# A change to a kernel

A Trainium2 kernel in raw Bass for eight cores. Each change is traced through the code before it is run; then its result is given, and at the end why.

## The inputs

From the reference program:

~~~python
D_MODEL = 2048
BATCH = 4
SEQ = 2048
DEPTH = 1
SSM_WIDTH = D_MODEL // 2
SSM_GROUP = 16
SSM_GROUPS = SSM_WIDTH // SSM_GROUP
SSM_STATE = 64
DT_MIN = 0.001
DT_MAX = 0.1
POOL_WIDTH = D_MODEL // 2
POOL_WINDOWS = (2, 4, 8, 16)
POOL_GROUP = POOL_WIDTH // len(POOL_WINDOWS)
N_BRANCH = 2
IN_WIDTH = SSM_WIDTH + POOL_WIDTH + N_BRANCH * D_MODEL
D_FF = 4 * D_MODEL
N_MOD = 6
LN_EPS = 1e-5
ALPHA = (2.0 * DEPTH) ** 0.25
BETA = (8.0 * DEPTH) ** -0.25
def setup_inputs(seed: int = 0) -> dict:
    key = jax.random.key(seed)
    ks = jax.random.split(key, 26)
    f32 = jnp.float32
    L = DEPTH
    def nrm(k, shape, scale):
        return jax.random.normal(k, shape, f32) * scale
    n_idx = jnp.arange(SSM_STATE, dtype=f32)
    return {
        'x': nrm(ks[0], (BATCH, SEQ, D_MODEL), 1.0),
        'c': nrm(ks[1], (BATCH, D_MODEL), 1.0),
        'w_ada': nrm(ks[2], (L, D_MODEL, N_MOD * D_MODEL), 0.5 * D_MODEL ** -0.5),
        'b_ada': nrm(ks[3], (L, N_MOD * D_MODEL), 0.02),
        'w_in': nrm(ks[4], (L, D_MODEL, IN_WIDTH), D_MODEL ** -0.5),
        'lam_re': -0.5 + nrm(ks[5], (L, SSM_GROUPS, SSM_STATE), 0.01),
        'lam_im': math.pi * n_idx + nrm(ks[6], (L, SSM_GROUPS, SSM_STATE), 0.01),
        'log_dt': jax.random.uniform(ks[7], (L, SSM_GROUPS), f32,
                                     math.log(DT_MIN), math.log(DT_MAX)),
        'ssm_b_re': nrm(ks[8], (L, SSM_GROUPS, SSM_STATE, SSM_GROUP), (2.0 * SSM_GROUP) ** -0.5),
        'ssm_b_im': nrm(ks[9], (L, SSM_GROUPS, SSM_STATE, SSM_GROUP), (2.0 * SSM_GROUP) ** -0.5),
        'ssm_c_re': nrm(ks[10], (L, SSM_GROUPS, SSM_GROUP, SSM_STATE), (2.0 * SSM_STATE) ** -0.5),
        'ssm_c_im': nrm(ks[11], (L, SSM_GROUPS, SSM_GROUP, SSM_STATE), (2.0 * SSM_STATE) ** -0.5),
        'ssm_d': nrm(ks[12], (L, SSM_WIDTH), 1.0),
        'w_glu_val': nrm(ks[13], (L, SSM_WIDTH, D_MODEL), BETA * SSM_WIDTH ** -0.5),
        'w_glu_gate': nrm(ks[14], (L, SSM_WIDTH, D_MODEL), SSM_WIDTH ** -0.5),
        'w_pool': nrm(ks[15], (L, len(POOL_WINDOWS), POOL_GROUP, POOL_GROUP), POOL_GROUP ** -0.5),
        'pool_scale': 1.0 + nrm(ks[16], (L, POOL_WIDTH), 0.1),
        'w_pool_out': nrm(ks[17], (L, POOL_WIDTH, D_MODEL), BETA * POOL_WIDTH ** -0.5),
        'w_out': nrm(ks[18], (L, D_MODEL, D_MODEL), BETA * D_MODEL ** -0.5),
        'ln1_g': 1.0 + nrm(ks[19], (L, D_MODEL), 0.02),
        'ln1_b': nrm(ks[20], (L, D_MODEL), 0.02),
        'w_ff1': nrm(ks[21], (L, D_MODEL, D_FF), D_MODEL ** -0.5),
        'w_ff2': nrm(ks[22], (L, D_FF, D_MODEL), BETA * D_FF ** -0.5),
        'ln2_g': 1.0 + nrm(ks[23], (L, D_MODEL), 0.02),
        'ln2_b': nrm(ks[24], (L, D_MODEL), 0.02),
    }
~~~

## The kernel

This version passes the check below. Parts that the changes do not touch are left out, as marked.

~~~python
import numpy as np
from contextlib import ExitStack
import concourse.bass as bass
import concourse.mybir as mybir
from concourse.bass_utils import run_bass_kernel_spmd
F32 = mybir.dt.float32
BF16 = mybir.dt.bfloat16
I32 = mybir.dt.int32
ALU = mybir.AluOpType
AF = mybir.ActivationFunctionType
AX = mybir.AxisListType
D = 2048
T = 1024
DFF = 8192
KB = 1024
ALPHA = float(2.0 ** 0.25)
EPS = 1e-5
TWO_PI = float(2.0 * np.pi)
SIN_SCALE = TWO_PI * 0.9999995
GELU_C = 1.5957691216057308
HALF_PI = float(np.pi / 2)
# ... lines 22 to 37 left out
def ff2_order(qd):
    return last_ff2_order() if qd == 3 else [(nb, j) for nb in range(4) for j in range(8)]
class Psum:
    def __init__(self):
# ... lines 42 to 49 stand in the diff
def psum_plan():
    p = Psum()
    p.claim("c")
    p.claim("lam")
    for i in range(4):
# ... lines 55 to 65 stand in the diff
                p.claim("trp", j, q)
        if j:
            for n2 in range(2):
# ... lines 69 to 84 left out
        for g2 in range(2):
# ... lines 86 to 174 left out
def build():
# ... lines 176 to 206 left out
    maskT_d = din("maskT", [128, 128])
    kvec_d = din("kvec", [128, 8])
# ... lines 209 to 214 left out
    with es:
        def sb(shape, dtype, name):
            return es.enter_context(nc.sbuf_tensor("s_" + name, list(shape), dtype))
        def sem(name):
            return es.enter_context(nc.semaphore(name))
        bank = [es.enter_context(nc.psum_tensor("bank%d" % i, [128, 512], F32)) for i in range(8)]
        ARENA = sb([128, 196 * 512], BF16, "arena")
        identf = sb([128, 128], F32, "identf")
        identb = sb([128, 128], BF16, "identb")
        flag = sb([128, 1], F32, "flag")
        crep = sb([128, 16, 128], BF16, "crep")
        modA = sb([128, 4, 16], F32, "modA")
        bcol = sb([128, 4, 16], F32, "bcol")
        sc1p = sb([128, 16], F32, "sc1p")
        G2 = sb([128, 16], F32, "G2")
# ... lines 230 to 235 stand in the diff
        xinit = sb([128, 2, 32], F32, "xinit")
        stat = sb([128, 2, 4, 6], F32, "stat")
        mv = sb([128, 8, 2], F32, "mv")
        rstd = sb([128, 8], F32, "rstd")
        nmr = sb([128, 8], F32, "nmr")
        sdv = sb([128, 8], F32, "sdv")
        bada = [sb([128, 512], F32, "bada%d" % i) for i in range(2)]
        bank_full = [sem("bank_full%d" % i) for i in range(8)]
        bank_free = [sem("bank_free%d" % i) for i in range(8)]
        c_ld = sem("c_ld")
        lam_ld = sem("lam_ld")
        bc_ld = [sem("bc_ld%d" % i) for i in range(4)]
        vec_ld = sem("vec_ld")
# ... lines 249 to 255 stand in the diff
        ln2_ld = sem("ln2_ld")
        out_st = sem("out_st")
        dve_step = sem("dve_step")
        small_rdy = sem("small_rdy")
# ... lines 260 to 270 stand in the diff
        std_rdy = sem("std_rdy")
        nbf_rdy = sem("nbf_rdy")
        xnmr_rdy = sem("xnmr_rdy")
# ... lines 274 to 292 left out
        def at_kb(off, n, dt):
            v = ARENA[:, off // 2:(off + n) // 2]
            return v.bitcast(dt) if dt != BF16 else v
        BIG, RB = 64 * KB, 152 * KB
        def carve(base, off, n, dt):
            return at_kb(base + off, n, dt)
        def fb(b):
            return bank[b][:]
        def bb(b):
            return bank[b].bitcast(BF16)[:]
        wb = [at_kb(o * KB, 16 * KB, BF16).rearrange("p (a b) -> p a b", a=16) for o in (0, 16, 168, 32, 128)]
        HTf = at_kb(32 * KB, 32 * KB, BF16)
        HT = HTf.rearrange("p (a b) -> p a b", a=16)
        small_f = lambda off, n: carve(BIG, off, n, F32)
        cT = small_f(0, 64)
        lll = small_f(128, 384)
# ... lines 309 to 315 stand in the diff
        LT = [small_f(16 * KB + 1024 * i, 1024).rearrange("p (g k) -> p g k", g=32) for i in range(8)]
        kang, kdec, msin, mcos, mag, magn, LTs, LTc = LT
        vst = [small_f(32 * KB + 512 * i, 512) for i in range(4)]
# ... lines 319 to 325 stand in the diff
        lamA = [carve(RB, 32 * KB + 512 * i, 512, F32) for i in range(3)]
        ld2 = carve(RB, 32 * KB + 1536, 8, F32)
        HT32 = HTf.bitcast(F32)
        T1 = carve(RB, 0, 2 * KB, F32).rearrange("p (g h) -> p g h", g=32)
        T2 = carve(RB, 2 * KB, 2 * KB, F32).rearrange("p (g h) -> p g h", g=32)
# ... lines 331 to 337 stand in the diff
        Cimn = carve(BIG, 80 * KB, 8 * KB, BF16).rearrange("p (g n) -> p g n", g=32)
        TC = carve(RB, 0, 16 * KB, F32).rearrange("p (g c) -> p g c", g=32)
# ... lines 340 to 363 stand in the diff
        upT = carve(BIG, 40 * KB, 33280, F32).rearrange("p (k j c) -> p k j c", k=8, j=8)
        pA = carve(BIG, 73 * KB, 4160, F32).rearrange("p (j c) -> p j c", j=8)
        pB = carve(BIG, 78 * KB, 4160, F32).rearrange("p (j c) -> p j c", j=8)
        rct = carve(BIG, 83 * KB, 4096, F32).rearrange("p (j c) -> p j c", j=8)
        pooledT = carve(RB, 0, 16 * KB, BF16).rearrange("p (k n) -> p k n", k=8)
        qsT = carve(BIG, 16 * KB, 16 * KB, BF16).rearrange("p (k n) -> p k n", k=8)
        merged = at_kb(128 * KB, 32 * KB, BF16).rearrange("p (j m c) -> p j m c", j=8, m=16)
        tmpA = at_kb(96 * KB, 16 * KB, F32).rearrange("p (m n) -> p m n", m=4)
        tmpB = at_kb(112 * KB, 16 * KB, F32).rearrange("p (m n) -> p m n", m=4)
        gate = [at_kb(160 * KB, 2 * KB, F32), at_kb(162 * KB, 2 * KB, F32)]
        mg1 = [at_kb((186 + 2 * i) * KB, 2 * KB, F32) for i in range(4)]
        mg2 = [at_kb(o * KB, 2 * KB, F32) for o in (164, 166, 184, 194)]
        xres = at_kb(64 * KB, 64 * KB, F32).rearrange("p (j d) -> p j d", j=8)
# ... lines 377 to 384 left out
        xpv = x_prev.rearrange("(c j) d -> c j d", j=8)
        xov = x_own.rearrange("(c j) d -> c j d", j=8)
        outv = out_d.rearrange("(c j) d -> c j d", j=8)
        def full(e, *key):
            b, n = at[key]
            e.wait_ge(bank_full[b], n + 1)
            return b
        def evicted(e, *keys):
            most = {}
            for key in keys:
                b, n = at[key]
                most[b] = max(most.get(b, 0), n + 1)
            for b in sorted(most):
                e.wait_ge(bank_free[b], most[b])
# ... lines 399 to 404 left out
        def pe_program(t):
            def claim(*key):
                b, n = at[key]
                if n:
                    t.wait_ge(bank_free[b], n)
                return b
            def group(key, n, lhs, rhs, cols=512):
# ... lines 412 to 414 left out
                i.then_inc(bank_full[b], 1)
# ... lines 416 to 419 left out
            def tr32(b, col0, in_ap, npart):
                return t.transpose(out=fb(b)[:, col0:col0 + npart], in_=in_ap, identity=identf[0:npart, 0:npart])
            def ada_columns(*name):
                w = weights(*name)
                b = claim(*name)
                for m in range(4):
                    for kc in range(16):
                        i = t.matmul(fb(b)[:, m:m + 1], lhsT=w[:, kc, m * 128:(m + 1) * 128], rhs=crep[:, kc, 0:1], start=(kc == 0), stop=(kc == 15))
                i.then_inc(bank_full[b], 1)
            def ada_row(*name):
                w = weights(*name)
                group(name, 16, lambda kc: crep[:, kc, :], lambda kc: w[:, kc, :])
# ... lines 432 to 438 stand in the diff
            t.wait_ge(small_rdy, 1)
            tr32(b, 64, lamA[2][0:32, :], 32).then_inc(bank_full[b], 1)
            for s in range(4):
# ... lines 442 to 449 left out
                i.then_inc(bank_full[b], 1)
            b = claim("vec")
            t.wait_ge(vec_ld, 16 * 6)
            tr32(b, 16, vst[1][0:16, :], 16)
            tr32(b, 32, vst[2][0:16, :], 16)
            tr32(b, 48, vst[3][0:8, :], 8)
            tr32(b, 128, bst[0:64, :], 64)
# ... lines 457 to 490 stand in the diff
                    for kk in range(16 // q):
                        kc = 16 // q * h + kk
                        i = t.transpose(out=bb(b)[:, kk * 128:(kk + 1) * 128], in_=src[:, kc * 128:(kc + 1) * 128], identity=identb[:])
                    i.then_inc(bank_full[b], 1)
            def u_rows(kind, j, h, w):
                for n2 in range(2):
                    group((kind, j, n2), 16, lambda kc: h[:, kc, :], lambda kc: w[n2][:, kc, :])
            def scan_in(kind, b8, U, tm):
                if b8 == 0:
                    evicted(t, *[("up" if kind == "p" else "uo", j, n2) for j in range(8) for n2 in range(2)])
                b = claim("ug" + kind, b8)
                for gi in range(8):
                    i = t.transpose(out=bb(b)[:, gi * 128:(gi + 1) * 128], in_=U[:, 8 * b8 + gi].rearrange("p i h -> p (i h)"), identity=identb[:])
                i.then_inc(bank_full[b], 1)
                evicted(t, ("ug" + kind, b8))
                for ri in range(2):
# ... lines 507 to 511 left out
                    i.then_inc(bank_full[b], 1)
            wu = [weights("wu", 0), weights("wu", 1)]
            for j in range(9):
                if j < 8:
                    t.wait_ge(nbf_rdy, j + 1)
# ... lines 517 to 524 left out
            for j in range(9):
                if j < 8:
                    t.wait_ge(nbf_rdy, 8 + j + 1)
# ... lines 528 to 532 left out
            for b8 in range(8):
                scan_in("o", b8, Uown, to)
                for g2 in range(2):
                    pr = slice(64 * g2, 64 * g2 + 64)
                    b = claim("xc", b8, g2)
                    t.wait_ge(x_rdy, b8 + 1)
                    for gi in range(4):
                        cols = slice(gi * 128, (gi + 1) * 128)
                        t.matmul(fb(b)[:, cols], lhsT=to.xre[pr, gi, :], rhs=Cre[pr, 4 * b8 + gi, :], start=True, stop=False)
                        i = t.matmul(fb(b)[:, cols], lhsT=to.xim[pr, gi, :], rhs=Cimn[pr, 4 * b8 + gi, :], start=False, stop=True)
                    i.then_inc(bank_full[b], 1)
# ... lines 544 to 546 left out
                    i.then_inc(bank_full[b], 1)
# ... lines 548 to 556 left out
                i.then_inc(bank_full[b], 1)
# ... lines 558 to 567 left out
            for gi in range(4):
                t.wait_ge(pooled_rdy, 2 * gi + 2)
# ... lines 570 to 597 left out
            def w_out_group(nb, j):
# ... lines 599 to 604 left out
                i.then_inc(bank_full[b], 1)
# ... lines 606 to 616 left out
            for qd in range(4):
# ... lines 618 to 625 left out
                for n, (nb, j) in enumerate(ff2_order(qd)):
# ... lines 627 to 632 left out
                    i.then_inc(bank_full[b], 1)
        def act_program(s):
            def trig(k, needs, **kw):
                if needs:
                    s.wait_ge(arg_rdy, needs)
                s.activation(**kw).then_inc(trig_rdy, 1)
            def small(out, in_, sem_):
                s.dma_start(out=out, in_=in_, allow_slow_non_contiguous=True).then_inc(sem_, 16)
# ... lines 641 to 647 left out
            small(bst[0:32, :], b_ada[0, 0:2 * D].rearrange("(r p) -> r p", p=128), vec_ld)
            small(bst[32:64, :], b_ada[0, 3 * D:5 * D].rearrange("(r p) -> r p", p=128), vec_ld)
            b = full(s, "c")
            s.activation(out=cact, in_=fb(b)[:, 0:16], func=AF.Silu).then_inc(bank_free[b], 1)
# ... lines 652 to 655 left out
            evicted(s, ("lam",))
            trig(0, 0, out=dt_t, in_=ldt, func=AF.Exp)
            trig(1, 1, out=m8[:], in_=a_t, func=AF.Exp, scale=8.0)
            trig(2, 2, out=magn, in_=kdec, func=AF.Exp, scale=-1.0)
            trig(3, 2, out=mag, in_=kdec, func=AF.Exp)
# ... lines 661 to 683 stand in the diff
                s.activation(out=sdv[:, j:j + 1], in_=mv[:, j, 1:2], func=AF.Sqrt, bias=EPS).then_inc(std_rdy, 1)
            def evict_transposes(kind, j, dst, scale, bias):
                for q in (0, 2):
                    b = full(s, kind, j, q)
                    for kk in range(4):
                        kc = 4 * q + kk
                        i = s.activation(out=dst(kc), in_=bb(b)[:, kk * 128:(kk + 1) * 128], func=AF.Identity, scale=scale[:, kc:kc + 1], bias=bias[:, kc:kc + 1])
                    i.then_inc(bank_free[b], 1)
            def modulated(kind, j, dst):
                b = full(s, kind, j, 0)
                for kc in range(8):
                    i = s.activation(out=dst(kc), in_=bb(b)[:, kc * 128:(kc + 1) * 128], func=AF.Identity, scale=sc1p[:, kc:kc + 1], bias=modA[:, 0, kc:kc + 1])
                i.then_inc(bank_free[b], 1)
            def normal(k, kind):
                j = k % 8
# ... lines 699 to 705 stand in the diff
            def evict_ug(kind, b8, tm):
                b = full(s, "ug" + kind, b8)
                if kind == "p" and b8:
# ... lines 709 to 711 left out
                s.activation(out=tm.ug.rearrange("p g c -> p (g c)"), in_=bb(b), func=AF.Copy).then_inc(bank_free[b], 1)
# ... lines 713 to 747 left out
            for b8 in range(8):
                evict_ug("o", b8, to)
                for g2 in range(2):
# ... lines 751 to 755 left out
                    s.activation(out=tmpC, in_=fb(b), func=AF.Copy).then_inc(bank_free[b], 1)
                    evicted(s, ("xc", b8, g2))
                    s.activation(out=sqb, in_=to.ysb, func=AF.Square).then_inc(sq_rdy, 1)
                    s.wait_ge(garg_rdy, q + 1)
                    s.activation(out=to.sg, in_=sqb, func=AF.Sigmoid, scale=GELU_C).then_inc(gsig_rdy, 1)
                b = full(s, "z", b8)
                s.activation(out=zT[:, b8, :], in_=bb(b), func=AF.Copy).then_inc(bank_free[b], 1)
            stage_end(s, 3, act_end)
            for k8 in range(8):
                for half in range(2):
                    b = full(s, "uq", k8, half)
                    s.activation(out=upT[:, k8, 4 * half:4 * half + 4, 2:130], in_=fb(b).rearrange("p (j c) -> p j c", j=4), func=AF.Copy).then_inc(bank_free[b], 1)
            for k8 in range(8):
                for half in range(2):
                    b = full(s, "pw", k8, half)
                    s.activation(out=qsT[:, k8, half * 512:(half + 1) * 512], in_=fb(b), func=AF.Identity, scale=pscale[:, k8:k8 + 1]).then_inc(bank_free[b], 1)
            def sigmoid(i, *key):
                b = full(s, *key)
                s.activation(out=gate[i % 2], in_=fb(b), func=AF.Sigmoid).then_inc(bank_free[b], 1)
            for mb in range(4):
# ... lines 776 to 789 left out
                for i in range(8):
                    b = full(s, "po", mb, i)
                    s.activation(out=tmpB[:, i // 2, (i % 2) * 512:(i % 2 + 1) * 512], in_=fb(b), func=AF.Copy).then_inc(bank_free[b], 1)
# ... lines 793 to 798 left out
            def normalise(j):
# ... lines 800 to 803 left out
                s.activation(out=nb2[j % 2], in_=xres[:, j, :], func=AF.Identity, scale=rstd[:, j:j + 1], bias=nmr[:, j:j + 1]).then_inc(norm_rdy, 1)
# ... lines 805 to 811 left out
            for qd in range(4):
                for i, (f, half) in enumerate(ff1_order(qd)):
# ... lines 814 to 817 left out
                    s.activation(out=rl[n % 2], in_=fb(b), func=AF.Relu).then_inc(bank_free[b], 1)
# ... lines 819 to 823 left out
            for j in range(8):
                deviation(24 + j)
                s.wait_ge(fshift_rdy, j + 1)
                s.activation(out=xres[:, j, :], in_=xres[:, j, :], func=AF.Identity, scale=rstd[:, j:j + 1], bias=nmr[:, j:j + 1]).then_inc(fact_rdy, 1)
        def dve_program(v):
# ... lines 829 to 834 left out
            def ada_columns_add(row, k, *name):
                b = full(v, *name)
                i = v.tensor_tensor(out=modA[:, row, 4 * k:4 * k + 4], in0=fb(b)[:, 0:4], in1=bcol[:, row, 4 * k:4 * k + 4], op=ALU.add)
                i.then_inc(bank_free[b], 1)
            def ada_row_add(n, dst, *name):
                b = full(v, *name)
                v.wait_ge(bada_ld[n % 2], 16 * (n // 2 + 1))
                v.tensor_tensor(out=dst, in0=fb(b), in1=bada[n % 2][:], op=ALU.add).then_inc(bank_free[b], 1)
            def dv(i):
                step(i)
# ... lines 845 to 851 stand in the diff
                v.tensor_copy(out=HT32[0:32, n * 2048:(n + 1) * 2048].rearrange("q (h g p) -> q h g p", h=16, g=2),
                              in_=bcA[n][0:32, :].rearrange("q (g p h) -> q h g p", g=2, p=64)).then_inc(permb_rdy, 1)
            b = full(v, "lam")
            v.tensor_copy(out=lll, in_=fb(b)[:, 0:96]).then_inc(bank_free[b], 1)
            evicted(v, ("c",))
            v.tensor_copy(out=crep[:], in_=cact.unsqueeze(2).broadcast_to([128, 16, 128])).then_inc(crep_rdy, 1)
            v.wait_ge(vec_ld, 16 * 6)
            v.tensor_copy(out=dst_[0:64, :].rearrange("q (i h) -> q i h", i=8), in_=dsm[0:64, :].unsqueeze(1).broadcast_to([64, 8, 16])).then_inc(small_rdy, 1)
            evicted(v, ("lam",))
            v.wait_ge(trig_rdy, 1)
            to_act(v.tensor_tensor(out=a_t, in0=lr, in1=dt_t, op=ALU.mult))
# ... lines 863 to 869 stand in the diff
            dv(v.tensor_tensor(out=kang, in0=b8(thn), in1=kv, op=ALU.mult))
            def less_whole(out, x, tmp, off):
                dv(v.tensor_scalar(out=tmp, in0=x, scalar1=off, scalar2=ROUND, op0=ALU.add, op1=ALU.add))
                to_act(v.scalar_tensor_tensor(out=out, in0=tmp, scalar=ROUND, in1=x, op0=ALU.subtract, op1=ALU.subtract))
            less_whole(msin, kang, msin, 0.0)
            less_whole(mcos, kang, mcos, 0.25)
# ... lines 876 to 881 stand in the diff
            step(v.tensor_tensor(out=tA, in0=lr, in1=lr, op=ALU.mult))
            step(v.tensor_tensor(out=tB, in0=li, in1=li, op=ALU.mult))
            settled()
            dv(v.tensor_tensor(out=den, in0=tA, in1=tB, op=ALU.add))
            dv(v.reciprocal(out=rden, in_=den))
            v.wait_ge(trig_rdy, 6)
# ... lines 888 to 909 left out
            bk16 = lambda a: a.unsqueeze(3).broadcast_to([128, 32, 8, 16])
            bj8 = lambda a: a.unsqueeze(2).broadcast_to([128, 32, 8, 16])
# ... lines 912 to 915 left out
                settled()
                return v.tensor_tensor(out=v4(out), in0=P1, in1=P2, op=op)
            dv(half_product(Rm[0], bb_re, pre, bb_im, pim, ALU.subtract))
# ... lines 919 to 944 stand in the diff
                    i = v.bn_stats(out=stat[:, 0, q, :], in_=rows[:, q * 512:(q + 1) * 512])
                step(i)
                deviation(k, 0)
            def deviation(k, half):
                j = k % 8
                settled()
                v.bn_aggr(out=mv[:, j, :], in_=stat[:, half].rearrange("p a b -> p (a b)")).then_inc(var_rdy, 1)
                v.wait_ge(std_rdy, k + 1)
                step(v.reciprocal(out=rstd[:, j:j + 1], in_=sdv[:, j:j + 1]))
# ... lines 954 to 962 stand in the diff
            def tile_factors(k):
                j = k % 8
                v.wait_ge(std_rdy, k + 1)
                step(v.reciprocal(out=rstd[:, j:j + 1], in_=sdv[:, j:j + 1]))
                settled()
                v.tensor_scalar(out=nmr[:, j:j + 1], in0=mv[:, j, 0:1], scalar1=rstd[:, j:j + 1], scalar2=-1.0, op0=ALU.mult, op1=ALU.mult).then_inc(xnmr_rdy, 1)
            def modulated(kind, j, dst):
                b = full(v, kind, j, 1)
                for kk in range(8):
                    i = v.tensor_scalar(out=dst(8 + kk), in0=bb(b)[:, kk * 128:(kk + 1) * 128], scalar1=sc1p[:, 8 + kk:9 + kk], scalar2=modA[:, 0, 8 + kk:9 + kk], op0=ALU.mult, op1=ALU.add)
                i.then_inc(bank_free[b], 1)
            def evict_transposes(kind, j, dst, scale, bias):
                for q in (1, 3):
                    b = full(v, kind, j, q)
                    for kk in range(4):
                        kc = 4 * q + kk
                        i = v.tensor_scalar(out=dst(kc), in0=bb(b)[:, kk * 128:(kk + 1) * 128], scalar1=scale[:, kc:kc + 1], scalar2=bias[:, kc:kc + 1], op0=ALU.mult, op1=ALU.add)
                    i.then_inc(bank_free[b], 1)
            def evict_u(kind, j, U):
                b = full(v, kind, j, 1)
                v.tensor_copy(out=U[:, 32:64, j, :], in_=fb(b).rearrange("p (g h) -> p g h", g=32)).then_inc(bank_free[b], 1)
            def scan(kind, b8, tm):
# ... lines 985 to 997 left out
                v.tensor_tensor(out=tm.t1, in0=s_im, in1=tcd, op=ALU.mult).then_inc(bank_free[b_im], 1)
                v.tensor_tensor(out=tm.t2, in0=s_re, in1=tsd, op=ALU.mult).then_inc(bank_free[b_re], 1)
# ... lines 1000 to 1016 left out
                if kind == "p":
# ... lines 1018 to 1027 left out
                    step(v.tensor_tensor(out=xinit[:, 1, gqs], in0=s1, in1=s2, op=ALU.add))
                    settled()
                    return
                tcr, tsr = TC[:, gqs, :], TS[:, gqs, :]
# ... lines 1032 to 1036 left out
                    full(v, "xc", b8 - 1, 1)
                step(v.tensor_tensor(out=tm.xre, in0=tm.t1, in1=tm.t2, op=ALU.subtract))
                settled()
                step(v.tensor_tensor(out=tm.t1, in0=tcr, in1=wi, op=ALU.mult))
# ... lines 1041 to 1049 stand in the diff
                    tile_stats(j + 2)
                if j >= 2:
                    full(v, "up", j - 2, 1)
                    v.wait_ge(tail_rdy, j - 1)
# ... lines 1054 to 1059 stand in the diff
            for b8 in range(8):
                scan("p", b8, tp)
            stage_end(v, 1, dve_end)
            for k in (8, 9):
                tile_stats(k)
                tile_factors(k)
            for j in range(8):
                if j + 2 < 8:
                    tile_stats(8 + j + 2)
                modulated("tro", j, lambda kc: HT[:, kc, j * 128:(j + 1) * 128])
# ... lines 1070 to 1075 left out
            for b8 in range(8):
                scan("o", b8, to)
                for g2 in range(2):
# ... lines 1079 to 1081 left out
                    v.tensor_tensor(out=to.ysb, in0=fb(b), in1=tmpC, op=ALU.add).then_inc(bank_free[b], 1)
# ... lines 1083 to 1085 left out
                    v.tensor_tensor(out=sqb, in0=sqb, in1=to.ysb, op=ALU.mult).then_inc(garg_rdy, 1)
# ... lines 1087 to 1089 left out
                    v.tensor_tensor(out=to.zt[:, :, :, g2, :].rearrange("p j q h -> p q j h"), in0=to.sg.rearrange("p (q j h) -> p q j h", q=4, j=8),
                                    in1=to.ysb.rearrange("p (q j h) -> p q j h", q=4, j=8), op=ALU.mult).then_inc(z_rdy, 1)
# ... lines 1092 to 1100 left out
            for k8 in range(8):
                b = full(v, "ut", k8)
                v.tensor_scalar(out=upT[:, k8, :, 0:2], in0=fb(b)[:, 0:16].rearrange("p (j c) -> p j c", j=8), scalar1=flag[:, 0:1], scalar2=None, op0=ALU.mult).then_inc(bank_free[b], 1)
            for gi in range(4):
                for a in range(2):
# ... lines 1106 to 1121 left out
                    v.wait_ge(rct_ld, 16 * (gi + 1))
# ... lines 1123 to 1126 left out
            for mb in range(4):
                cell = lambda tile, i: tile[:, i // 2, (i % 2) * 512:(i % 2 + 1) * 512]
                for i in range(8):
                    b = full(v, "val", mb, i)
                    evicted(v, ("gate", mb, i))
                    v.tensor_tensor(out=cell(tmpA, i), in0=fb(b), in1=gate[i % 2], op=ALU.mult).then_inc(bank_free[b], 1)
# ... lines 1133 to 1136 left out
                for i in range(8):
# ... lines 1138 to 1141 left out
                    v.tensor_tensor(out=merged[:, half, 4 * mb + i // 2, :], in0=gate[i % 2].rearrange("p (j c) -> p j c", j=4),
                                    in1=cell(tmpA, i).rearrange("p (j c) -> p j c", j=4), op=ALU.add).then_inc(merged_rdy, 1)
# ... lines 1144 to 1151 left out
            v.tensor_tensor(out=G2[:], in0=G2[:], in1=lnA[:, 0, :], op=ALU.mult).then_inc(g2b2_rdy, 1)
            v.wait_ge(g2b2_rdy, 1)
            def residual_add(n, nb, j):
# ... lines 1155 to 1158 left out
                v.tensor_tensor(out=tq[n % 4], in0=fb(b), in1=mg1[nb], op=ALU.mult).then_inc(bank_free[b], 1)
                evicted(v, ("wo", nb, j))
                step(v.scalar_tensor_tensor(out=xres[:, j, ns], in0=xres[:, j, ns], scalar=ALPHA, in1=tq[n % 4], op0=ALU.mult, op1=ALU.add))
            def norm_part(j):
                settled()
                stats(16 + j, xres[:, j, :])
                v.tensor_scalar(out=nmr[:, j:j + 1], in0=mv[:, j, 0:1], scalar1=rstd[:, j:j + 1], scalar2=-1.0, op0=ALU.mult, op1=ALU.mult).then_inc(lnmr_rdy, 1)
# ... lines 1166 to 1178 left out
            def second_residual(j):
# ... lines 1180 to 1185 left out
                v.scalar_tensor_tensor(out=xres[:, j, :], in0=ln1[1], scalar=ALPHA, in1=xres[:, j, :], op0=ALU.mult, op1=ALU.add).then_inc(res_rdy, 1)
            def mlp_add(n, qd, nb, j):
                ns = slice(nb * 512, (nb + 1) * 512)
                b = full(v, "f2", qd, nb, j)
                v.tensor_tensor(out=tf[n % 4], in0=fb(b), in1=mg2[nb], op=ALU.mult).then_inc(bank_free[b], 1)
# ... lines 1191 to 1216 left out
            def last_norm(j):
                deviation(24 + j, j % 2)
                v.tensor_scalar(out=nmr[:, j:j + 1], in0=mv[:, j, 0:1], scalar1=rstd[:, j:j + 1], scalar2=-1.0, op0=ALU.mult, op1=ALU.mult).then_inc(fshift_rdy, 1)
            def last_scale(j):
# ... lines 1221 to 1224 left out
                v.tensor_tensor(out=xres[:, j, :], in0=xres[:, j, :], in1=ln2[1], op=ALU.add).then_inc(fout_rdy, 1)
# ... lines 1226 to 1280 left out
        def sp_program(y):
            def small(out, in_, sem_):
                y.dma_start(out=out, in_=in_, allow_slow_non_contiguous=True).then_inc(sem_, 16)
            small(identf[:], identf_d, c_ld)
# ... lines 1285 to 1304 stand in the diff
            stage_end(y, 3, None)
            for gi in range(4):
                if gi:
                    y.wait_ge(pooled_rdy, 2 * gi)
                y.dma_start(out=rct, in_=rc_d[gi:gi + 1, :].rearrange("o (j c) -> o j c", j=8).broadcast_to([128, 8, 128])).then_inc(rct_ld, 16)
            for k in range(4):
                bias(4 + k, ("g2", k), 5 * D + k * 512)
            for j in range(8):
# ... lines 1313 to 1318 left out
                y.dma_start(out=xres[:, j, :], in_=xov[:, j, :]).then_inc(xres_ld[j], 16)
            full(y, "wo", 1, 7)
            y.dma_start(out=ln1[0], in_=ln1_g.broadcast_to([128, D])).then_inc(ln1_ld, 16)
            y.dma_start(out=ln1[1], in_=ln1_b.broadcast_to([128, D])).then_inc(ln1_ld, 16)
# ... lines 1323 to 1325 left out
            y.dma_start(out=ln2[0], in_=ln2_g.broadcast_to([128, D])).then_inc(ln2_ld, 16)
            y.dma_start(out=ln2[1], in_=ln2_b.broadcast_to([128, D])).then_inc(ln2_ld, 16)
# ... lines 1328 to 1348 left out
def _consts(half):
    identf = np.eye(128, dtype=np.float32)
    ih = np.arange(128) // 16
    maskT = (ih[None, :] >= ih[:, None]).astype(np.float32)
    kvec = np.tile(np.arange(7, -1, -1, dtype=np.float32)[None, :], (128, 1))
# ... lines 1354 to 1357 left out
    return dict(identf=identf, maskT=maskT, kvec=kvec, iota=iota, rc=rc)
# ... lines 1359 to 1395 left out
~~~

## The check

Each version is built for the chip and then run in the instruction-level simulator with its race detector on. The run must end, and the outputs must be finite and agree with the reference within bounds. A version can fail by a data race, a semaphore race, a deadlock, NaN or inf, wrong values, a read of memory that it has not written, or a refusal by the build. The simulator fills memory that was never written with NaN and refuses most reads of bytes that still belong to an earlier tile.

## Change 1, to the kernel above

~~~diff
--- before.py
+++ after.py
@@ -42,8 +42,11 @@
         self.at = {}
         self.uses = [0] * 8
         self.turn = 0
+        self.skip = None
     def claim(self, *key):
         b = self.turn
+        if b == self.skip:
+            b = (b + 1) % 8
         self.turn = (b + 1) % 8
         self.at[key] = (b, self.uses[b])
         self.uses[b] += 1
@@ -55,11 +58,13 @@
         p.claim("perm", i)
     p.claim("vec")
     p.claim("ada")
+    p.skip = 7
     for r in range(2):
         for g8 in range(4):
             p.claim("minT", r, g8)
     for g4 in range(16):
         p.claim("toep", g4)
+    p.skip = None
     for j in range(9):
         if j < 8:
             for q in range(2):
@@ -230,6 +235,8 @@
         B2 = sb([128, 16], F32, "B2")
         lnA = sb([128, 2, 16], F32, "lnA")
         pscale = sb([128, 8], F32, "pscale")
+        dvec = sb([128, 64], F32, "dvec")
+        maskT = sb([128, 128], F32, "maskT")
         th8n = sb([128, 32], F32, "th8n")
         m8 = sb([128, 32], F32, "m8")
         tail = sb([128, 16, 16], BF16, "tail")
@@ -249,7 +256,7 @@
         tab_ld = sem("tab_ld")
         w_ld = [sem("w_ld%d" % i) for i in range(5)]
         bada_ld = [sem("bada_ld0"), sem("bada_ld1")]
-        xt_ld = [sem("xt_ld0"), sem("xt_ld1")]
+        xt_ld = [sem("xt_ld%d" % i) for i in range(3)]
         rct_ld = sem("rct_ld")
         xres_ld = [sem("xres_ld%d" % j) for j in range(8)]
         ln1_ld = sem("ln1_ld")
@@ -260,11 +267,11 @@
         permb_rdy = sem("permb_rdy")
         permc_rdy = sem("permc_rdy")
         ada_read = sem("ada_read")
-        diag_rdy = sem("diag_rdy")
         crep_rdy = sem("crep_rdy")
         arg_rdy = sem("arg_rdy")
         trig_rdy = sem("trig_rdy")
         mats_rdy = sem("mats_rdy")
+        skip_rdy = sem("skip_rdy")
         mod_rdy = sem("mod_rdy")
         res_rdy = sem("res_rdy")
         var_rdy = sem("var_rdy")
@@ -309,7 +316,6 @@
         lr, li, ldt = [small_f(128 * i, 128) for i in (1, 2, 3)]
         g16 = lambda off: small_f(off, 2 * KB).rearrange("p (g h) -> p g h", g=32)
         bre, bim, Cq_re, Cq_im = [g16((1 + 2 * i) * KB) for i in range(4)]
-        dvec = small_f(35 * KB + 512, 256)
         cact = small_f(9 * KB + 256, 64)
         dt_t, a_t, th_t, abm1, abim, den, rden, fre, fim, tA, tB, thn = [small_f(10 * KB + 128 * i, 128) for i in range(12)]
         bb_re, bb_im = g16(12 * KB), g16(14 * KB)
@@ -319,7 +325,6 @@
         dsm = small_f(34 * KB, 64)
         dst_ = small_f(34 * KB + 64, 512)
         bst = small_f(35 * KB, 512)
-        maskT = small_f(36 * KB, 512)
         kvec = small_f(36 * KB + 512, 32)
         iota = small_f(37 * KB, 512)
         bcA = [carve(RB, 8 * KB * i, 8 * KB, F32) for i in range(4)]
@@ -331,7 +336,6 @@
         P1 = carve(RB, 0, 16 * KB, F32).rearrange("p (g k h) -> p g k h", g=32, k=8)
         P2 = carve(RB, 16 * KB, 16 * KB, F32).rearrange("p (g k h) -> p g k h", g=32, k=8)
         Rm = [HTf[:, 4096 * i:4096 * (i + 1)].rearrange("p (g n) -> p g n", g=32) for i in range(2)]
-        Dg = [small_f((16 + 2 * i) * KB, 2 * KB).rearrange("p (a b) -> p a b", a=4) for i in range(4)]
         MinT = carve(BIG, 40 * KB, 16 * KB, BF16).rearrange("p (g r m) -> p g r m", g=32, r=2)
         Tsb = carve(BIG, 56 * KB, 16 * KB, BF16).rearrange("p (g n) -> p g n", g=64)
         Cre = carve(BIG, 72 * KB, 8 * KB, BF16).rearrange("p (g n) -> p g n", g=32)
@@ -340,24 +344,24 @@
         TS = carve(RB, 16 * KB, 16 * KB, F32).rearrange("p (g c) -> p g c", g=32)
         turns = HTf[:, 8192:16384].bitcast(F32).rearrange("p (g c) -> p g c", g=32)
         whole = carve(BIG, 0, 16 * KB, F32).rearrange("p (g c) -> p g c", g=32)
-        xt = [at_kb(186 * KB, 8 * KB, F32), carve(BIG, 24 * KB, 8 * KB, F32)]
+        xt = [at_kb(186 * KB, 8 * KB, F32), carve(BIG, 24 * KB, 8 * KB, F32), carve(BIG, 16 * KB, 8 * KB, F32)]
         nbf = [carve(BIG, 32 * KB, 4 * KB, BF16), carve(BIG, 36 * KB, 4 * KB, BF16)]
-        Uprev = HTf[:, 0:8192].rearrange("p (g i h) -> p g i h", g=64, i=8)
+        Uprev = carve(BIG, 0, 16 * KB, BF16).rearrange("p (g i h) -> p g i h", g=64, i=8)
         hpT = [HTf[:, 8192 + 2048 * i:10240 + 2048 * i].rearrange("p (a b) -> p a b", a=16) for i in range(2)]
         Uown = carve(BIG, 0, 16 * KB, BF16).rearrange("p (g i h) -> p g i h", g=64, i=8)
         class ScanTiles:
-            def __init__(self, base):
-                self.ug = carve(BIG, base, 2048, BF16).rearrange("p (g c) -> p g c", g=8)
-                f4 = lambda o, n: carve(BIG, base + o, n, F32).rearrange("p (g c) -> p g c", g=4)
+            def __init__(self, region, base):
+                self.ug = carve(region, base, 2048, BF16).rearrange("p (g c) -> p g c", g=8)
+                f4 = lambda o, n: carve(region, base + o, n, F32).rearrange("p (g c) -> p g c", g=4)
                 self.vre, self.vim, self.t1, self.t2 = [f4(2048 * i, 2048) for i in range(1, 5)]
                 self.wre, self.wim = f4(10240, 2064), f4(12352, 2064)
-                self.xre = carve(BIG, base + 14464, 1024, BF16).rearrange("p (g c) -> p g c", g=4)
-                self.xim = carve(BIG, base + 15488, 1024, BF16).rearrange("p (g c) -> p g c", g=4)
-                self.ysb = carve(BIG, base + 16512, 2048, F32)
-                self.sg = carve(BIG, base + 18560, 2048, F32)
-                self.zt = carve(BIG, base + 20608, 2048, BF16).rearrange("p (j q g2 h) -> p j q g2 h", j=8, q=4, g2=2)
-        tp = ScanTiles(0)
-        to = ScanTiles(16 * KB)
+                self.xre = carve(region, base + 14464, 1024, BF16).rearrange("p (g c) -> p g c", g=4)
+                self.xim = carve(region, base + 15488, 1024, BF16).rearrange("p (g c) -> p g c", g=4)
+                self.ysb = carve(region, base + 16512, 2048, F32)
+                self.sg = carve(region, base + 18560, 2048, F32)
+                self.zt = carve(region, base + 20608, 2048, BF16).rearrange("p (j q g2 h) -> p j q g2 h", j=8, q=4, g2=2)
+        tp = ScanTiles(32 * KB, 0)
+        to = ScanTiles(BIG, 16 * KB)
         zT = carve(BIG, 0, 16 * KB, BF16).rearrange("p (b n) -> p b n", b=8)
         tmpC = to.t1.rearrange("p g c -> p (g c)")
         sqb = to.t2.rearrange("p g c -> p (g c)")
@@ -432,7 +436,7 @@
             t.wait_ge(c_ld, 16 * 2)
             b = claim("c")
             tr32(b, 0, vst[0][0:16, :], 16).then_inc(bank_full[b], 1)
-            t.wait_ge(lam_ld, 16 * 3)
+            t.wait_ge(lam_ld, 16 * 4)
             b = claim("lam")
             tr32(b, 0, lamA[0][0:32, :], 32)
             tr32(b, 32, lamA[1][0:32, :], 32)
@@ -457,34 +461,39 @@
             t.wait_ge(small_rdy, 2)
             tr32(b, 64, dst_[0:64, :], 64).then_inc(bank_full[b], 1)
             t.wait_ge(crep_rdy, 1)
-            b = claim("ada")
+            ab = claim("ada")
+            def matrices_in():
+                t.wait_ge(mats_rdy, 1)
+                for r in range(2):
+                    for g8 in range(4):
+                        b = claim("minT", r, g8)
+                        for gi in range(8):
+                            i = t.transpose(out=bb(b)[:, gi * 128:(gi + 1) * 128], in_=Rm[r][:, g8 * 8 + gi, :], identity=identb[:])
+                        i.then_inc(bank_full[b], 1)
+            def toeplitz(g4):
+                pr = slice(64 * (g4 % 2), 64 * (g4 % 2) + 64)
+                b = claim("toep", g4)
+                for gi in range(4):
+                    gq = (g4 // 2) * 4 + gi
+                    cols = slice(gi * 128, (gi + 1) * 128)
+                    t.matmul(fb(b)[:, cols], lhsT=Rm[0][pr, gq, :], rhs=Cre[pr, gq, :], start=True, stop=False)
+                    i = t.matmul(fb(b)[:, cols], lhsT=Rm[1][pr, gq, :], rhs=Cimn[pr, gq, :], start=False, stop=True)
+                i.then_inc(bank_full[b], 1)
             for n in range(8):
                 w = weights("ada", n).rearrange("p a b -> p (a b)").rearrange("p (k n) -> p k n", k=4)
                 for m in range(16):
                     for kc in range(4):
-                        i = t.matmul(fb(b)[:, 16 * n + m:16 * n + m + 1], lhsT=w[:, kc, m * 128:(m + 1) * 128],
+                        i = t.matmul(fb(ab)[:, 16 * n + m:16 * n + m + 1], lhsT=w[:, kc, m * 128:(m + 1) * 128],
                                      rhs=crep[:, 4 * (n % 4) + kc, 0:1], start=(kc == 0), stop=(kc == 3))
                 if n < 7:
                     i.then_inc(ada_read, 1)
-            i.then_inc(bank_full[b], 1)
-            t.wait_ge(mats_rdy, 1)
-            for r in range(2):
-                for g8 in range(4):
-                    b = claim("minT", r, g8)
-                    for gi in range(8):
-                        i = t.transpose(out=bb(b)[:, gi * 128:(gi + 1) * 128], in_=Rm[r][:, g8 * 8 + gi, :], identity=identb[:])
-                    i.then_inc(bank_full[b], 1)
-            for g4 in range(16):
-                pr = slice(64 * (g4 % 2), 64 * (g4 % 2) + 64)
-                b = claim("toep", g4)
-                t.wait_ge(diag_rdy, g4 + 1)
-                for gi in range(4):
-                    gq = (g4 // 2) * 4 + gi
-                    cols = slice(gi * 128, (gi + 1) * 128)
-                    t.matmul(fb(b)[:, cols], lhsT=Rm[0][pr, gq, :], rhs=Cre[pr, gq, :], start=True, stop=False)
-                    t.matmul(fb(b)[:, cols], lhsT=Rm[1][pr, gq, :], rhs=Cimn[pr, gq, :], start=False, stop=False)
-                    i = t.matmul(fb(b)[:, cols], lhsT=identf[:], rhs=Dg[g4 % 4][:, gi, :], start=False, stop=True)
-                i.then_inc(bank_full[b], 1)
+                else:
+                    i.then_inc(bank_full[ab], 1)
+                if n == 5:
+                    matrices_in()
+                if n >= 6:
+                    for g4 in range(8):
+                        toeplitz(8 * (n - 6) + g4)
             def transposes(kind, j, src, q):
                 for h in range(q):
                     b = claim(kind, j, h)
@@ -661,23 +670,11 @@
             trig(4, 3, out=LTs, in_=msin, func=AF.Sin, scale=-SIN_SCALE)
             trig(5, 4, out=LTc, in_=mcos, func=AF.Sin, scale=-SIN_SCALE, bias=HALF_PI)
             trig(6, 5, out=TS, in_=whole, func=AF.Sin, scale=-SIN_SCALE)
-            trig(7, 6, out=TC, in_=whole, func=AF.Sin, scale=-SIN_SCALE, bias=HALF_PI)
-            def diagonals(g4):
-                for gi in range(4):
-                    g = 2 * ((g4 // 2) * 4 + gi) + g4 % 2
-                    i = s.activation(out=Dg[g4 % 4][:, gi, :], in_=identf[:], func=AF.Identity, scale=dvec[:, g:g + 1])
-                i.then_inc(diag_rdy, 1)
-            s.wait_ge(mats_rdy, 1)
-            evicted(s, ("vec",))
-            for g4 in range(4):
-                diagonals(g4)
+            trig(7, 6, out=TC, in_=TC, func=AF.Sin, scale=-SIN_SCALE, bias=HALF_PI)
             for r in range(2):
                 for g8 in range(4):
                     b = full(s, "minT", r, g8)
                     s.activation(out=MinT[:, g8 * 8:(g8 + 1) * 8, r, :], in_=bb(b).rearrange("p (g m) -> p g m", g=8), func=AF.Copy).then_inc(bank_free[b], 1)
-            for g4 in range(4, 16):
-                full(s, "toep", g4 - 4)
-                diagonals(g4)
             def deviation(k):
                 j = k % 8
                 s.wait_ge(var_rdy, k + 1)
@@ -699,7 +696,7 @@
                 s.wait_ge(xnmr_rdy, k + 1)
                 if j >= 2:
                     full(s, kind, j - 2, 1)
-                s.activation(out=nbf[j % 2], in_=xt[j % 2], func=AF.Identity, scale=rstd[:, j:j + 1], bias=nmr[:, j:j + 1]).then_inc(nbf_rdy, 1)
+                s.activation(out=nbf[j % 2], in_=xt[k % 3], func=AF.Identity, scale=rstd[:, j:j + 1], bias=nmr[:, j:j + 1]).then_inc(nbf_rdy, 1)
             def evict_u(kind, j, U):
                 b = full(s, kind, j, 0)
                 s.activation(out=U[:, 0:32, j, :], in_=fb(b).rearrange("p (g h) -> p g h", g=32), func=AF.Copy).then_inc(bank_free[b], 1)
@@ -845,7 +842,7 @@
                 settled()
             def to_act(i):
                 i.then_inc(arg_rdy, 1)
-            v.wait_ge(lam_ld, 16 * 3)
+            v.wait_ge(lam_ld, 16 * 4)
             v.tensor_copy(out=lamA[2][0:32, :].rearrange("q (a p) -> q a p", a=2), in_=ld2[0:32, :].unsqueeze(2).broadcast_to([32, 2, 64])).then_inc(small_rdy, 1)
             for n in (0, 1):
                 v.wait_ge(bc_ld[n], 16)
@@ -863,7 +860,6 @@
             dv(v.tensor_tensor(out=th_t, in0=li, in1=dt_t, op=ALU.mult))
             v.wait_ge(arg_rdy, 1)
             dv(v.tensor_scalar(out=thn, in0=th_t, scalar1=1.0 / TWO_PI, scalar2=None, op0=ALU.mult))
-            v.wait_ge(tab_ld, 16 * 4)
             kv = kvec.unsqueeze(1).broadcast_to([128, 32, 8])
             b8 = lambda a: a.unsqueeze(2).broadcast_to([128, 32, 8])
             to_act(v.tensor_tensor(out=kdec, in0=b8(a_t), in1=kv, op=ALU.mult))
@@ -876,6 +872,11 @@
             for n, dst in enumerate((bre, bim, Cq_re, Cq_im)):
                 b = full(v, "perm", n)
                 v.tensor_copy(out=dst, in_=fb(b).rearrange("p (h g) -> p g h", h=16)).then_inc(bank_free[b], 1)
+            b = full(v, "vec")
+            v.tensor_copy(out=lnA[:].rearrange("p a b -> p (a b)"), in_=fb(b)[:, 16:48])
+            v.tensor_copy(out=pscale[:], in_=fb(b)[:, 48:56])
+            v.tensor_copy(out=bcol[:].rearrange("p a b -> p (a b)"), in_=fb(b)[:, 128:192])
+            v.tensor_copy(out=dvec[:], in_=fb(b)[:, 64:128]).then_inc(bank_free[b], 1)
             step(v.tensor_copy(out=identb[:], in_=identf[:]))
             evicted(v, *[("perm", n) for n in range(4)])
             dv(v.tensor_scalar(out=th8n[:], in0=thn, scalar1=8.0, scalar2=None, op0=ALU.mult))
@@ -919,26 +920,23 @@
             dv(half_product(Rm[1], bb_re, pim, bb_im, pre, ALU.add))
             dv(half_product(Cre, Cq_re, nre, Cq_im, nim, ALU.add))
             half_product(Cimn, Cq_re, nim, Cq_im, nre, ALU.subtract).then_inc(mats_rdy, 1)
+            v.wait_ge(tab_ld, 16 * 3)
             dv(v.tensor_tensor(out=turns, in0=th8n[:].unsqueeze(2).broadcast_to([128, 32, 128]), in1=iota.unsqueeze(1).broadcast_to([128, 32, 128]), op=ALU.mult))
             v.wait_ge(mats_rdy, 1)
             less_whole(whole, turns, whole, 0.0)
-            v.wait_ge(trig_rdy, 7)
-            less_whole(whole, turns, whole, 0.25)
-            b = full(v, "vec")
-            v.tensor_copy(out=lnA[:].rearrange("p a b -> p (a b)"), in_=fb(b)[:, 16:48])
-            v.tensor_copy(out=pscale[:], in_=fb(b)[:, 48:56])
-            v.tensor_copy(out=bcol[:].rearrange("p a b -> p (a b)"), in_=fb(b)[:, 128:192])
-            v.tensor_copy(out=dvec, in_=fb(b)[:, 64:128]).then_inc(bank_free[b], 1)
+            less_whole(TC, turns, TC, 0.25)
+            def triangle(g4):
+                b = full(v, "toep", g4)
+                tg = Tsb.rearrange("p (q two) n -> p q two n", two=2)[:, (g4 // 2) * 4:(g4 // 2) * 4 + 4, g4 % 2, :]
+                v.tensor_tensor(out=tg, in0=fb(b).rearrange("p (a b) -> p a b", a=4), in1=maskT[:].unsqueeze(1).broadcast_to([128, 4, 128]), op=ALU.mult).then_inc(bank_free[b], 1)
+            for g4 in range(8):
+                triangle(g4)
             b = full(v, "ada")
             step(v.tensor_reduce(out=modA[:, 0:2, :], in_=fb(b)[:, 0:128].rearrange("p (r q m) -> p r m q", r=2, q=4), axis=AX.X, op=ALU.add))
             settled()
             v.tensor_tensor(out=modA[:, 0:2, :], in0=modA[:, 0:2, :], in1=bcol[:, 0:2, :], op=ALU.add).then_inc(bank_free[b], 1)
             evicted(v, ("ada",), ("vec",))
             v.tensor_scalar(out=sc1p[:], in0=modA[:, 1, :], scalar1=1.0, scalar2=None, op0=ALU.add).then_inc(mod_rdy, 1)
-            for g4 in range(16):
-                b = full(v, "toep", g4)
-                tg = Tsb.rearrange("p (q two) n -> p q two n", two=2)[:, (g4 // 2) * 4:(g4 // 2) * 4 + 4, g4 % 2, :]
-                v.tensor_tensor(out=tg, in0=fb(b).rearrange("p (a b) -> p a b", a=4), in1=maskT.unsqueeze(1).broadcast_to([128, 4, 128]), op=ALU.mult).then_inc(bank_free[b], 1)
             def stats(k, rows):
                 j = k % 8
                 for q in range(4):
@@ -954,9 +952,9 @@
                 settled()
             def tile_stats(k):
                 j = k % 8
-                v.wait_ge(xt_ld[j % 2], 16 * (k // 2 + 1))
+                v.wait_ge(xt_ld[k % 3], 16 * (k // 3 + 1))
                 for q in range(4):
-                    i = v.bn_stats(out=stat[:, 0, q, :], in_=xt[j % 2][:, q * 512:(q + 1) * 512])
+                    i = v.bn_stats(out=stat[:, 0, q, :], in_=xt[k % 3][:, q * 512:(q + 1) * 512])
                 step(i)
                 settled()
                 v.bn_aggr(out=mv[:, j, :], in_=stat[:, 0].rearrange("p a b -> p (a b)")).then_inc(var_rdy, 1)
@@ -1041,9 +1039,14 @@
                 step(v.tensor_tensor(out=tm.t2, in0=tsr, in1=wr, op=ALU.mult))
                 settled()
                 v.tensor_tensor(out=tm.xim, in0=tm.t1, in1=tm.t2, op=ALU.add).then_inc(x_rdy, 1)
+            def skip(j):
+                for g in range(8 * j, 8 * j + 8):
+                    v.scalar_tensor_tensor(out=Tsb[:, g, :], in0=identb[:], scalar=dvec[:, g:g + 1], in1=Tsb[:, g, :], op0=ALU.mult, op1=ALU.add).then_inc(skip_rdy, 1)
             for k in (0, 1):
                 tile_stats(k)
                 tile_factors(k)
+            for g4 in range(8, 16):
+                triangle(g4)
             v.wait_ge(mod_rdy, 1)
             for j in range(8):
                 if j + 2 < 8:
@@ -1054,6 +1057,9 @@
                 modulated("trp", j, lambda kc: hpT[j % 2][:, kc, :])
                 if j + 2 < 8:
                     tile_factors(j + 2)
+                if j == 0:
+                    evicted(v, *[("toep", g4) for g4 in range(16)])
+                skip(j)
                 if j:
                     evict_u("up", j - 1, Uprev)
             evict_u("up", 7, Uprev)
@@ -1285,20 +1291,22 @@
             small(lamA[0][0:32, :], lam_re.rearrange("(gq g2) p -> gq (g2 p)", g2=2), lam_ld)
             small(lamA[1][0:32, :], lam_im.rearrange("(gq g2) p -> gq (g2 p)", g2=2), lam_ld)
             small(ld2[0:32, :], log_dt.rearrange("(gq g2) -> gq g2", g2=2), lam_ld)
+            small(kvec, kvec_d, lam_ld)
             small(bcA[0][0:32, :], sb_re.rearrange("(gq g2) p h -> gq (g2 p h)", g2=2), bc_ld[0])
             small(bcA[1][0:32, :], sb_im.rearrange("(gq g2) p h -> gq (g2 p h)", g2=2), bc_ld[1])
-            small(kvec, kvec_d, tab_ld)
             small(iota, iota_d, tab_ld)
-            small(maskT, maskT_d, tab_ld)
+            small(maskT[:], maskT_d, tab_ld)
             small(flag[:], flag_d, tab_ld)
             def bias(n, name, n0):
                 if n >= 2:
                     evicted(y, (("g1", "g2")[(n - 2) // 4], (n - 2) % 4))
                 y.dma_start(out=bada[n % 2][:], in_=b_ada[:, n0:n0 + 512].broadcast_to([128, 512])).then_inc(bada_ld[n % 2], 16)
             for k in range(16):
-                if k >= 2:
-                    y.wait_ge(nbf_rdy, k - 1)
-                y.dma_start(out=xt[k % 2], in_=(xpv if k < 8 else xov)[:, k % 8, :]).then_inc(xt_ld[k % 2], 16)
+                if k == 2:
+                    y.wait_ge(mats_rdy, 1)
+                if k >= 3:
+                    y.wait_ge(nbf_rdy, k - 2)
+                y.dma_start(out=xt[k % 3], in_=(xpv if k < 8 else xov)[:, k % 8, :]).then_inc(xt_ld[k % 3], 16)
             for k in range(4):
                 bias(k, ("g1", k), 2 * D + k * 512)
             stage_end(y, 2, None)
~~~

### Trace

1. Hunks in order.
- `Psum.skip`: claims between `ada` and the end of `toep` step over bank 7.
- New tensors `dvec` (256 B) and `maskT` (512 B), taken out of the arena.
- `xt_ld` has three semaphores; `diag_rdy` goes, `skip_rdy` comes; `Dg` goes.
- `xt[2]` sits at 80-88 KB, `Uprev` moves to 64-80 KB, `tp` moves to 32 KB.
- PE: `lam_ld` wait becomes 64; `minT` and `toep` run inside the `ada` loop.
- ACT: `trig(7)` works in place on `TC`; `diagonals` goes; `normal` reads `xt[k % 3]`.
- DVE: the `vec` read comes earlier; `less_whole(TC, ...)`; triangles split 8 and 8; `skip(j)` added.
- SP: `kvec` counts on `lam_ld`, `tab_ld` falls to three loads, and `xt` is paced over three slots.

2. Banks. `c`=0, `lam`=1, `perm`=2-5, `vec`=6, `ada`=7, leaving turn 0. The minT claims get 0,1,2,3,4,5,6 and then, with turn 7 skipped, 0. toep 0-15 get 1,2,3,4,5,6,0,1,2,3,4,5,6,0,1,2. Turn is then 3 for `trp`. The PE issues minT and toep in plan order. Bank 7 is next claimed with n=1, and the `modA` add frees it. The open `ada` bank has no other writer, and each of its columns closes its own four-matmul group, so the `first_mm` clearing of the zero region loses nothing.

3. Can the PE block inside the `ada` loop? At n=5 it waits `mats_rdy`. Before that, DVE needs `perm` and `vec`, both issued ahead of `ada`, plus trig values from ACT. The minT in bank 6 needs `vec` freed, which DVE now does before `mats_rdy`. The eighth minT (bank 0) needs the first one evicted by ACT after `trig(7)`, which needs six `arg_rdy`. The six are a_t, kdec, msin, mcos, whole and TC, none of which needs the PE after `mats_rdy`. No cycle here.

4. Toeplitz at n=6: toep 0-6 use banks 1-6 and 0 after the minT evictions, and toep 7 (bank 1) needs `triangle(0)`. DVE runs triangles 0-7 before `full(v, "ada")`. At n=7 the PE increments `bank_full[ab]` first, then issues toep 8-15. Toep 8-14 need triangles 1-7. Toep 15 (bank 2) needs `triangle(8)`, which comes after `tile_factors(0)` and `(1)` on DVE. Those wait for `std_rdy` from ACT, whose printed predecessors are only the minT evictions; `normal` for j below 2 has no bank wait. ACT's exact interleaving is left out, but tiles 0 and 1 need no PE result. The chain runs forward.

5. Constant loads. `lam_ld` has four loads and both printed waits ask for 64, so `kvec` has landed before `kdec`. `tab_ld` has three and DVE waits 48 before `turns`; that also covers `maskT` and `flag`. A left-out wait for 64 on `tab_ld` would hang, but none is printed.

6. `TC` overlaps `P1`, whose last reader is the `Cimn` product. `v.wait_ge(mats_rdy, 1)` stands before both `less_whole` calls. The first operation is wrapped in `dv`, so the second reads settled data. `trig(7)` waits six args and overwrites its input element by element. The dropped `trig_rdy` 7 wait protected `whole` from being rewritten, and that rewrite is gone.

7. `xt` ring. Load 2 goes over `LT` (80-88 KB) after `mats_rdy`; every `LT` read precedes the settled product that increments it. Load 3 (slot 0) waits `nbf_rdy` 1, load 8 (slot 2) waits 6, load 15 (slot 0) waits 13, the count after tile 12. The DVE waits are 16*(k//3+1): tile 8 on slot 2 waits 48, from loads 2, 5 and 8. Tile k-3's statistics finished before its `xnmr_rdy`, which precedes its `nbf_rdy`. Counts match.

8. `tp` at 32 KB. Used by kind "p": ug, vre, vim, t1, t2, wre, wim, at offsets 0-14416, ending before 48 KB. That lies over `Rm`, not over `hpT` (48-56 KB). `Rm`'s last PE reads precede `ugp` on the PE, whose MATMULs complete in order. Can the own `HT` writes hit live `tp`? They need `tro` transposes, hence `nbf_rdy` 9, hence `xnmr_rdy` 9, which DVE issues after all eight `scan("p", ...)`. Ordered. `wb[3]` also lies at 32 KB; its load point is left out, but the old `Uprev` held those bytes over the same stage.

9. `Uprev` over `whole` (64-80 KB): the DVE copy of `("up", 0, 1)` follows PE `up`, which follows `nbf_rdy` from ACT. ACT is strict FIFO, so `trig(6)` is past. `Uown` shares these bytes: its first write needs PE group `uo`, issued after the last `scan_in("p", ...)` transposes that read `Uprev`. `to` (80-102.6 KB) covers `xt[1]`, `xt[2]` and `nbf`, but first gets `ug` after every `uo` eviction. Nothing collides.

10. Old low constants: `nbf[1]` covers `kvec` and `iota`. `iota` is read by `turns` before the statistics, so `normal(1)` comes later. `maskT` and `dvec` are read after `nbf` writing begins, and both have left that region.

11. `skip`: Tsb index g is `(q two)` with g = 2*gq + parity, the same index the removed `Dg` used in `dvec`. The mask is 1 on the diagonal, so adding after masking gives the same sum apart from one more bf16 rounding. Operands are SBUF, all starting at partition 0, with an fp32 `[128,1]` scalar: legal. Is same-engine read after write covered? The Trainium skill says the Vector DRAIN does not make it safe; `evicted` over all 16 toep keys waits for the triangle completions, and `evicted(v, ("ada",), ("vec",))` for `dvec`. The skips touch disjoint g.

12. No printed line waits on `skip_rdy`. Is the PE read of `Tsb` in the own stage ordered? `scan_in` waits for every `up` eviction; DVE issues `evict_u("up", 7, Uprev)` after `skip(7)`, and the VectorE queue is strict FIFO, so its `bank_free` increment comes after all 64 skips. The unused semaphore is harmless.

13. Earlier `vec` reads: the increment is on the last copy, `dvec`. `bcol` is read after `evicted`-class waits or a later `settled()`. `pscale` reaches ACT only in the pooling stage, long past.

14. Space, bytes per partition. The arena is 200704. Printed small tensors: identf 512, identb 256, flag 4, crep 4096, modA and bcol 512, sc1p, G2 and B2 192, lnA 128, pscale 32, th8n and m8 256, tail 512, xinit 256, stat 192, mv 64, rstd, nmr and sdv 96, bada 4096: 11204. New: 768. The total is 212676 against about 212,800 (about 208 KiB), leaving a little over 100, also with flag padded to 32. It fits on printed lines; constants or tensors in left-out lines could consume the margin.

15. Weighing: no printed access is left unordered and no cycle appears. The riskiest new access is the PE read of `Tsb` after `skip`, closed by `evict_u("up", 7, Uprev)` with `scan_in`'s `evicted`. The remaining doubts are the narrow SBUF margin and left-out waits. The forecast is a pass.

Verdict before the run: it passes the check (chance of passing: 83 in 100).

### Result

The version passed the check. It also gave the right result on a Trainium2 chip.

## Why change 1 passed

A near version deadlocked:

~~~text
DeadlockException: Deadlock detected!
simulate(): machine quiescent with 5 timeline(s) still parked — deadlock:
  Core 0: PE waits for ACT, ACT waits for DVE, DVE waits for PE.
  Core 0: PE is stuck at I-720 (EventSemaphore, just before kernel.py:479): bank_free1 (Sem109) is 2 and must be >= 3. ACT I-11142 (Activation, kernel.py:692) would add 1, but comes 56 instructions after I-11086, where ACT is stuck; 88 more instructions would add to it.
[cut]
~~~

From that version to this one (the hunks that bear on the fault; 5 others are left out):

~~~diff
--- before.py
+++ after.py
@@ -921,9 +926,10 @@
             less_whole(whole, turns, whole, 0.0)
             less_whole(TC, turns, TC, 0.25)
-            b = full(v, "vec")
-            v.tensor_copy(out=lnA[:].rearrange("p a b -> p (a b)"), in_=fb(b)[:, 16:48])
-            v.tensor_copy(out=pscale[:], in_=fb(b)[:, 48:56])
-            v.tensor_copy(out=bcol[:].rearrange("p a b -> p (a b)"), in_=fb(b)[:, 128:192])
-            v.tensor_copy(out=dvec[:], in_=fb(b)[:, 64:128]).then_inc(bank_free[b], 1)
+            def triangle(g4):
+                b = full(v, "toep", g4)
+                tg = Tsb.rearrange("p (q two) n -> p q two n", two=2)[:, (g4 // 2) * 4:(g4 // 2) * 4 + 4, g4 % 2, :]
+                v.tensor_tensor(out=tg, in0=fb(b).rearrange("p (a b) -> p a b", a=4), in1=maskT[:].unsqueeze(1).broadcast_to([128, 4, 128]), op=ALU.mult).then_inc(bank_free[b], 1)
+            for g4 in range(8):
+                triangle(g4)
             b = full(v, "ada")
             step(v.tensor_reduce(out=modA[:, 0:2, :], in_=fb(b)[:, 0:128].rearrange("p (r q m) -> p r m q", r=2, q=4), axis=AX.X, op=ALU.add))
@@ -932,8 +938,4 @@
             evicted(v, ("ada",), ("vec",))
             v.tensor_scalar(out=sc1p[:], in0=modA[:, 1, :], scalar1=1.0, scalar2=None, op0=ALU.add).then_inc(mod_rdy, 1)
-            for g4 in range(16):
-                b = full(v, "toep", g4)
-                tg = Tsb.rearrange("p (q two) n -> p q two n", two=2)[:, (g4 // 2) * 4:(g4 // 2) * 4 + 4, g4 % 2, :]
-                v.tensor_tensor(out=tg, in0=fb(b).rearrange("p (a b) -> p a b", a=4), in1=maskT.unsqueeze(1).broadcast_to([128, 4, 128]), op=ALU.mult).then_inc(bank_free[b], 1)
             def stats(k, rows):
                 j = k % 8
~~~

The likeliest break is the PE and DVE order around bank 1. `toeplitz(0..7)` runs inside the `ada` loop at n == 6, while `i.then_inc(bank_full[ab], 1)` comes only at n == 7. With bank 7 skipped, seven banks serve toep: toep 0 and toep 7 both get bank 1. Its first four uses are `lam`, `minT` (0,1), toep 0, toep 7, so toep 7 must see `bank_free` at 3, and the third increment is `triangle(0)`. This version runs `for g4 in range(8): triangle(g4)` ahead of `b = full(v, "ada")`, so the count arrives.

The near version reached `full(v, "ada")` first and ran all 16 multiplies after it. Its message fits: PE stuck at I-720, `bank_free1` "is 2 and must be >= 3", `lam` and `minT` alone having counted. DVE waits for the PE's `ada`, likely at `full(v, "ada")`, and ACT for DVE, likely on `var_rdy`. The ACT I-11142 that the message names is a later adder to that semaphore; the missing third count is DVE's.

The rule comes from the code: `claim` waits for every earlier use of a bank to be evicted. The earlier kernel issued toep only after `ada` was complete.

The trace in hindsight. The forecast was right, and step 4 decided it: toep 7 needs `triangle(0)`, and DVE runs triangles 0-7 before `full(v, "ada")`. Step 15 ranked the `skip` access as riskiest; the near run shows that step 4's order was.

One false number, in step 9: "`to` (80-102.6 KB)". The end is 20608 + 2048 = 22656 bytes above 80 KB, that is 102.125 KB; the overlap finding stands.

The total of step 14 (212676) recounts correctly, and the pass settles the doubt about left-out tensors. Steps 4, 8 and 5 left ACT's interleaving, the load into `wb[3]` and unseen `tab_ld` waits open; the pass, on simulator and chip, shows no hang or wrong value from them.

To carry over. When bank-recycling work is moved inside another group that is still open, count each bank's uses and check that the engine freeing them does so before it waits for the open group's final increment.
